# A change to a kernel

A Trainium2 kernel in raw Bass. Each change is traced through the code before it is run; then its result is given, and at the end why.

## The inputs

From the reference program:

~~~python
D_MODEL = 1024
BATCH = 1
SEQ = 512
DEPTH = 1
MEM_LEN = 256
HEAD_DIM = 64
CHUNK = 128
A_GROUPS = 4
A_WIDTH = D_MODEL // 2
A_GROUP_W = A_WIDTH // A_GROUPS
SWA_HEADS = 4
SWA_KV_HEADS = 2
SWA_WIDTH = SWA_HEADS * HEAD_DIM
SWA_KV_WIDTH = SWA_KV_HEADS * HEAD_DIM
WINDOW = 128
MEM_HEADS = 4
MEM_WIDTH = MEM_HEADS * HEAD_DIM
MIX_WIDTH = A_WIDTH + SWA_WIDTH + MEM_WIDTH
IN_WIDTH = 2 * A_WIDTH + SWA_WIDTH + 2 * SWA_KV_WIDTH + MEM_WIDTH + MIX_WIDTH
N_BUCKETS = 32
MAX_DISTANCE = 128
EPS = 1e-6
NEG = -1e30
CHUNK_2 = 64
Q_BLOCK = 128
N_HEADS = 16
N_KV_HEADS = 4
ROPE_DIM = HEAD_DIM // 4
ROPE_THETA = 500000.0
IDX_HEADS = 8
IDX_DIM = 64
TOPK_MAX = 256
SSD_D_INNER = 2 * D_MODEL
SSD_HEAD_DIM = 64
SSD_HEADS = SSD_D_INNER // SSD_HEAD_DIM
SSD_GROUPS = 4
SSD_STATE = 128
SSD_CONV = 4
SSD_XBC = SSD_D_INNER + 2 * SSD_GROUPS * SSD_STATE
N_EXPERT_GROUPS = 4
EXPERTS_PER_GROUP = 8
EXPERT_TOPK = 2
EXPERT_HIDDEN = 256
Q_W = N_HEADS * HEAD_DIM
IN_PROJ_W = sum(SPLITS)
def setup_inputs(seed=0):
    out = dict(first_inputs(seed))
    for name, value in second_inputs(seed + 1).items():
        if name != "x":
            out[name + "_2"] = value
    return out
def setup_inputs(seed=0):
    import zlib
    import numpy as np
    out = dict(_drawn_inputs(seed))
    spreads = {}
    factors = {'mem_norm_g': 4.134,
     'v_norm_b': 4.674,
     'attn_sinks': 4.891,
     'attn_norm_2': 2.69,
     'q_norm_2': 8.0,
     'k_norm_2': 7.108,
     'idx_k_norm_2': 5.445,
     'conv_b_2': 2.752,
     'ssd_norm_2': 3.827,
     'ffn_norm_2': 2.819,
     'b_route_group_2': 4.547,
     'b_route_expert_2': 5.974,
     'd_skip_2': 2.997}
    for name, (base, spread) in spreads.items():
        noise = np.random.default_rng([zlib.crc32(name.encode()), seed]).standard_normal(out[name].shape)
        drawn = base * np.exp(spread * noise) if base else spread * noise
        out[name] = __import__('jax').numpy.asarray(drawn.astype(out[name].dtype))
    for name, factor in factors.items():
        out[name] = (out[name] * factor).astype(out[name].dtype)
    return out
~~~

## The kernel

This version passes the check below. Parts that the changes do not touch are left out, as marked.

~~~python
from contextlib import ExitStack
import numpy as np
import concourse.bass as bass
from concourse import mybir
F32 = mybir.dt.float32
F32R = mybir.dt.float32r
ALU = mybir.AluOpType
ACT = mybir.ActivationFunctionType
AX = mybir.AxisListType
P = 128
S = 512
D = 1024
TT = S // P
KC = D // P
HALF = KC // 2
# ... lines 16 to 18 left out
HD = 64
# ... lines 20 to 33 left out
BANKS = 4
ALL = (0, 1, 2, 3)
class Turns:
# ... lines 37 to 39 left out
    def take(self, banks=None):
        s = self.k % 2
        self.k += 1
        if banks is None:
            self.whole(self.k)
        return s
# ... lines 46 to 53 left out
    def see(self):
        s = self.k % 2
        self.k += 1
        self.eng.wait_ge(self.full, self.k)
        return s
    def skip(self, n=1):
        self.k += n
# ... lines 61 to 95 left out
def program(nc, d, out):
# ... lines 97 to 101 left out
    mT_dram = nc.dram_tensor("merged_scratch", [P, KC, S], F32, kind="Internal").ap()
    gates_dram = [nc.dram_tensor(f"gate_scratch{i}", [P, 4, 512], F32, kind="Internal").ap() for i in range(5)]
    e_gate, e_up, e_down = (d[n][0].rearrange("g e k n -> (g e) k n") for n in ("w_gate_2", "w_up_2", "w_down_2"))
    with ExitStack() as ctx:
        def sb(name, shape, dt=F32):
            return ctx.enter_context(nc.sbuf_tensor(name, shape, dt))
        def sem(name):
            return ctx.enter_context(nc.semaphore(name))
        ident, tri, flip, ones = (sb(n, [P, P]) for n in ("ident", "tri", "flip", "ones"))
# ... lines 111 to 118 left out
        ffn_kp = sb("ffn_kp", [P, KC])
# ... lines 120 to 123 left out
        w_rt = sb("w_rt", [P, KC, 36])
        st = sb("st", [P, 10, 64])
# ... lines 126 to 128 left out
        ps = [ctx.enter_context(nc.psum_tensor(f"ps{i}", [P, 4, 512], F32)) for i in range(2)]
# ... lines 130 to 138 left out
        def at(name, kib, shape, dt=F32):
            size = int(np.prod(shape[1:])) * 4
            assert kib * 1024 + size <= ARENA * 1024, name
            return nc.alloc_sbuf_tensor_at(name, shape, dt, offset=base + int(kib * 1024))
        xres = at("xres", 0, [P, TT, D])
        hi = at("hi", 118, [P, KC, S], F32R)
        lo = at("lo", 134, [P, KC, S], F32R)
# ... lines 146 to 152 left out
        yT = at("yT", 32, [P, KC, S])
# ... lines 154 to 157 left out
        zT = at("zT", 64, [P, KC, S])
# ... lines 159 to 167 left out
        sg = at("sg", 0, [P, KC, S])
        qt = at("qt", 16, [P, TT, 1024])
        yah = at("yah", 16, [P, KC, S], F32R)
        iqt, iqT = at("iqt", 32, [P, TT, 512]), at("iqT", 40, [P, 4, S])
        yal = at("yal", 32, [P, KC, S], F32R)
# ... lines 173 to 178 left out
        dtt = at("dtt", 0, [P, 8, TT, 32])
        sqr, rel = at("sqr", 92, [P, TT, 512]), [at("rel0", 100, [P, 4, 512]), at("rel1", 68, [P, 4, 512])]
        score, ikT = at("score", 108, [P, 3, 512]), at("ikT", 114, [P, S])
        smt = at("smt", 116, [P, TT, SMALL])
        small = at("small", 108, [SMALL, S])
        ws_hi, ws_lo = at("ws_hi", 56, [P, 2, HALF, SMALL], F32R), at("ws_lo", 60, [P, 2, HALF, SMALL], F32R)
        mT = at("mT", 100, [P, KC, S])
        xd, xe = at("xd", 0, [P, 32, HD]), at("xe", 8, [P, 32, HD])
        yoff = at("yoff", 104, [P, 32, HD])
        xtok = at("xtok", 16, [P, TT, 2048])
        bT, cT, btok = at("bT", 48, [P, 4, S]), at("cT", 56, [P, 4, S]), at("btok", 64, [P, TT, 512])
        cpad = at("cpad", 72, [P, 4, 3 + S])
        xsT = [at("xsT0", 80.125, [P, 4, S]), at("xsT1", 88.25, [P, 4, S])]
        decay = at("decay", 72, [P, 32, P])
        state = at("state", 88.25, [P, 2048])
        cb = at("cb", 96.25, [P, 4, P])
        dts = at("dts", 98.25, [P, 3, TT, 32])
        z_first = at("z_first", 100, [P, TT, 512])
        gate_early, gate_next = at("gate_early", 60, [P, 4, 512]), at("gate_next", 40, [P, 4, 512])
        gate_out = [at(f"gate_out{i}", 100 + 4 * i, [P, TT, 256]) for i in range(1)]
        acs_rows = at("acs_rows", 114, [P, S])
        acs = at("acs", 116, [P, 4, TT, 32])
        mask_r, ident_r = at("mask_r", 112, [P, P], F32R), at("ident_r", 112.5, [P, P], F32R)
        sgb = at("sgb", 72, [P, KC, S])
        sz = [at(f"sz{g}", k, [P, TT, 512]) for g, k in enumerate((64, 48, 56, 88.25))]
        both = at("both", 64, [P, 4, 512])
        junk3 = at("junk3", 96.25, [P, 512])
        hT = [at(f"hT{i}", k, [P, HALF, S]) for i, k in enumerate((166, 182))]
        xn2, junk4 = at("xn2", 150, [P, TT, D]), at("junk4", 16, [P, D])
        rt = at("rt", 174, [P, 14, TT, 36])
        hot, cnt = at("hot", 134, [P, 2, TT, N_EXP]), at("cnt", 135, [P, 8, 32])
        ends = at("ends", 136, [P, 2 * OVER_PAIRS, N_EXP])
        hot_r, hot_c = at("hot_r", 138, [P, 2 * TT, P], F32R), at("hot_c", 142, [P, 2 * TT, PAIRS], F32R)
        over_c = at("over_c", 142.5, [P, 2 * TT, OVER_PAIRS], F32R)
        pos = at("pos", 143, [P, 8, 2 * TT])
        steps8, starts = at("steps8", 143.5, [P, 8]), at("starts", 143.5625, [P, OVER_PAIRS])
        rowc = at("rowc", 143.75, [P, N_EXP])
# ... lines 216 to 222 stand in the diff
        w_dn = [at(f"w_dn{i}", k, [P, 2, D]) for i, k in enumerate((38, 62, 86, 110, 134, 158))]
        xg = [at(f"xg{i}", k, [P, D]) for i, k in enumerate((190, 194, 182))]
        yg = [at(f"yg{i}", k, [P, D]) for i, k in enumerate((166, 170, 174))]
        back = at("back", 22, [P, 2 * TT, D])
        def q_factors(b):
            first = 16 * query_block(b) + 4 * (b % 4)
            return st[:, 8, first:first + 4]
        def gain(name, k):
            return cols[:, ROWS_A[name] + k:ROWS_A[name] + k + 1]
        x_in, mem_in, par_in, more_in = sem("x_in"), sem("mem_in"), sem("par_in"), sem("more_in")
        w_in_sem = [sem("w_even_in"), sem("w_odd_in")]
        w_split = sem("w_split")
        w_used = sem("w_used")
        bank_full = sem("bank_full")
        ya_split = sem("ya_split")
        turn_full = sem("turn_full")
        turn_free = [sem("turn_free0"), sem("turn_free1")]
        cols_ready, setup_done = sem("cols_ready"), sem("setup_done")
        rms_ready, rows_ready = sem("rms_ready"), sem("rows_ready")
        tile_ready, root_ready, unit_ready, tile_rows = (sem(n) for n in ("tile_ready", "root_ready", "unit_ready", "tile_rows"))
        hi_ready, lo_ready = sem("hi_ready"), sem("lo_ready")
        brow_ready, bias_out, bias_in = sem("brow_ready"), sem("bias_out"), sem("bias_in")
        wspT_ready, u_ready, v_ready, v_normed = sem("wspT_ready"), sem("u_ready"), sem("v_ready"), sem("v_normed")
        ya_ready, y1_gated = sem("ya_ready"), sem("y1_gated")
        qkv1_ready, mkv_ready, z1_ready = sem("qkv1_ready"), sem("mkv_ready"), sem("z1_ready")
        max_ready, exp_ready = sem("max_ready"), sem("exp_ready")
        s_full, s_free, t_full, v_full = (sem(n) for n in ("s_full", "s_free", "t_full", "v_full"))
        pT_ready = [sem("pT_ready_first"), sem("pT_ready_second")]
        den_ready, r_full, share_ready = sem("den_ready"), sem("r_full"), sem("share_ready")
        y_made, yah_ready = sem("y_made"), sem("yah_ready")
        ss_ready = sem("ss_ready")
        wo_ready, wo_tile, x1_saved, x1_back = sem("wo_ready"), sem("wo_tile"), sem("x1_saved"), sem("x1_back")
        post_root, small_turned = sem("post_root"), sem("small_turned")
        iq_ready, small_ready, kv_ready, q_ready = sem("iq_ready"), sem("small_ready"), sem("kv_ready"), sem("q_ready")
        iq_rows, k_rows, q_rows = sem("iq_rows"), sem("k_rows"), sem("q_rows")
        iqT_ready, kT_ready, qT_ready, rel_ready = sem("iqT_ready"), sem("kT_ready"), sem("qT_ready"), sem("rel_ready")
        sq_q_ready, sq_q_used = sem("sq_q_ready"), sem("sq_q_used")
        sq_ready, rel_used, sga_ready = sem("sq_ready"), sem("rel_used"), sem("sga_ready")
        conv_in, conv_out, xs_ready, xtok_ready = sem("conv_in"), sem("conv_out"), sem("xs_ready"), sem("xtok_ready")
        dt_step, dt_act = sem("dt_step"), sem("dt_act")
        acs_ready, e_ready, m_ready = sem("acs_ready"), sem("e_ready"), sem("m_ready")
        xd_ready, xe_ready, st_ready = sem("xd_ready"), sem("xe_ready"), sem("st_ready")
        mT_saved, mT_back, ssd_done, sgb_back = sem("mT_saved"), sem("mT_back"), sem("ssd_done"), sem("sgb_back")
        sz_back = [sem(f"sz_back{g}") for g in range(3)]
        gate_saved = [sem(f"gate_saved{i}") for i in range(7)]
        acs_copied = sem("acs_copied")
# ... lines 269 to 275 stand in the diff
        turned, xT_ready, gu_done, sa_ready, act_ready = (sem(n) for n in ("turned", "xT_ready", "gu_done", "sa_ready", "act_ready"))
        act_turned, actT_ready, dn_done, y_ready = (sem(n) for n in ("act_turned", "actT_ready", "dn_done", "y_ready"))
        back_in = [sem(f"back_in{t}") for t in range(TT)]
        out_ready = sem("out_ready")
        out_done = sem("out_done")
        mT_ready = sem("mT_ready")
        yal_ready = sem("yal_ready")
        JOBS = 38
        LO_CHUNKS = 6 * KC + HALF
        JOB_MQ, JOB_SMALL, JOB_Z = 4, 9, 27
        job_ends = []
        pieces = {}
        chunks_done = [0]
        block = ctx.enter_context(nc.Block())
        params = [
            (ident[:], d["c_ident"]),
            (rows_b[:], d["conv_w_2"][0].rearrange("k (c p) -> (k c) p", p=P)),
        ]
        for name, key in (("pre", "pre_norm_g"), ("mem", "mem_norm_g"), ("attn", "attn_norm_2"), ("ffn", "ffn_norm_2"),
                          ("ssd", "ssd_norm_2"), ("conv_b", "conv_b_2")):
            v = d[key][0].rearrange("(c p) -> c p", p=P)
            params.append((rows_a[ROWS_A[name]:ROWS_A[name] + v.shape[0], :], v))
        PARAMS = 16 * len(params)
        more_params = [
            (tri[:], d["c_tri"]), (flip[:], d["c_flip"]), (bucket[:], d["c_bucket"]), (outside[:], d["c_outside"]),
            (relb[:], d["rel_bias"]), (wsp[:], d["w_spatial"][0].rearrange("g t s -> t g s")),
            (cos[:], d["c_cos"].rearrange("(t p) f -> p t f", p=P)), (sin[:], d["c_sin"].rearrange("(t p) f -> p t f", p=P)),
            (order[:], d["c_order"]), (iota[:], d["c_iota"]), (token[:], d["c_token"]),
            (ffn_kp[:], d["ffn_norm_2"][0].rearrange("(p k) -> p k", p=P)),
            (w_rt[:, :, 0:4], d["w_route_group_2"][0].rearrange("(k p) n -> p k n", p=P)),
            (w_rt[:, :, 4:36], d["w_route_expert_2"][0].rearrange("(k p) n -> p k n", p=P)),
        ]
        for dst, v in ((v_g[:], d["v_norm_g"][0]), (v_b[:], d["v_norm_b"][0]), (post_g[:], d["post_norm_g"][0]),
                       (b_s[:], d["b_spatial"][0].rearrange("g t -> (g t)")),
                       (sinks[:], d["attn_sinks"][0]), (q_g[:], d["q_norm_2"][0]), (k_g[:], d["k_norm_2"][0]),
                       (ik_g[:], d["idx_k_norm_2"][0]), (dt_b[:], d["dt_bias_2"][0]), (a_log[:], d["a_log_2"][0]),
                       (d_skip[:], d["d_skip_2"][0]), (b_rt[:, 0:4], d["b_route_group_2"][0]),
                       (b_rt[:, 4:36], d["b_route_expert_2"][0])):
# ... lines 314 to 317 left out
        for half in range(2):
# ... lines 319 to 321 left out
        def _(sp):
# ... lines 323 to 352 left out
            for h in range(2):
                rows = slice(512 * h, 512 * (h + 1))
# ... lines 355 to 431 left out
        def _(pe):
            turns = Turns(pe, turn_full, turn_free)
# ... lines 434 to 437 left out
            everything = slice(None)
# ... lines 439 to 443 left out
            def half_ends(last, half):
                last.then_inc(w_used if half == 0 else turn_full, 1)
# ... lines 446 to 449 left out
            def job(banks=None):
                s = turns.take(banks)
# ... lines 452 to 456 left out
            def feature_chunks(x=x_parts, chunks=4, n=S, more=None, ready=None, banks=None):
                s, turn = job(banks)
                for half in range(2):
                    b = weights()
                    for m in range(chunks):
                        if half == 0 and m in (banks or ()):
                            turns.bank(m, turn)
                        for k in range(HALF):
# ... lines 465 to 468 left out
                            last = matmul3(pe, ps[s][:, m, 0:n], w, parts(x, everything, HALF * half + k, slice(0, n)),
# ... lines 470 to 481 left out
            def token_chunks(x=x_parts, n=512, tiles=range(TT), ready=None, banks=None):
                s, turn = job(banks)
                for half in range(2):
                    b = weights()
                    for t in tiles:
                        if half == 0 and t in (banks or ()):
                            turns.bank(t, turn)
                        for k in range(HALF):
                            if ready is not None and t == 0 and HALF * half + k >= ready[0]:
                                pe.wait_ge(lo_ready, ready[1] + HALF * half + k + 1)
                            last = matmul3(pe, ps[s][:, t, 0:n],
                                           parts(x, everything, HALF * half + k, slice(P * t, P * (t + 1))),
                                           parts(w_parts, everything, b, k, slice(0, n)),
# ... lines 495 to 501 left out
            def tokens_by_tile():
                s, _ = job()
                for half in range(2):
                    b = weights()
                    for t in range(TT):
                        for k in range(HALF):
                            last = matmul3(pe, ps[s][:, t, :], parts(x_parts, everything, HALF * half + k, slice(P * t, P * (t + 1))),
                                           parts(w_parts, everything, b, k, slice(0, 512)),
# ... lines 510 to 513 left out
            def turn_rows(rows, tiles=range(TT), chunks=KC):
                for c0 in range(0, chunks, 4):
                    s = turns.take(ALL if c0 else None)
                    for c in range(4):
                        if c0:
                            turns.bank(c, turns.k)
                        for t in tiles:
                            last = pe.transpose(ps[s][:, c, P * t:P * (t + 1)], rows(t, c0 + c), ident[:])
                    last.then_inc(turn_full, 1)
            def turn_units(rows, unit, tiles=range(TT)):
                for c0 in (0, 4):
                    s = turns.take()
# ... lines 526 to 528 left out
                    last.then_inc(turn_full, 1)
            def turn_tiles(unit, base):
                sets = [turns.take(), None]
# ... lines 532 to 538 left out
                sets[1] = turns.take()
                turn(0, 1)
                for t in range(1, TT):
                    pe.wait_ge(unit_ready, base + t + 1)
                    for i in range(2):
                        last = turn(t, i)
                        if t == TT - 1:
                            last.then_inc(turn_full, 1)
            pe.wait_ge(par_in, PARAMS)
            s = turns.take()
            pe.transpose(ps[s][:, 0, 0:N_ROWS_A], rows_a[:], ident[0:N_ROWS_A, 0:N_ROWS_A])
            pe.transpose(ps[s][:, 0, N_ROWS_A:N_ROWS_A + N_ROWS_B], rows_b[:], ident[0:N_ROWS_B, 0:N_ROWS_B])\
                .then_inc(turn_full, 1)
# ... lines 552 to 554 left out
            def mem_values(s, b, half):
                for t in range(2):
                    for k in range(HALF):
                        last = matmul3(pe, ps[s][:, 2 + t, 0:MEM],
                                       parts(x_parts, everything, HALF * half + k, slice(P * t, P * (t + 1))),
                                       parts(w_parts, everything, b, k, slice(256, 512)),
# ... lines 561 to 566 left out
            def swa_values(s, b, half):
                for t in range(TT):
                    for k in range(HALF):
                        last = matmul3(pe, ps[s][:, 3, P * t:P * (t + 1)],
                                       parts(x_parts, everything, HALF * half + k, slice(P * t, P * (t + 1))),
                                       parts(w_parts, everything, b, k, slice(384, 512)),
                                       half == 0 and k == 0 and t == 0, half == 1 and k == HALF - 1 and t == TT - 1)
                return last
            features(chunks=3, more=swa_values, ready=KC)
            pe.wait_ge(more_in, MORE_PARAMS)
            s = turns.take()
            pe.matmul(ps[s][0:4, 1, 0:384], relb[:], bucket[:], start=True, stop=True)
            for g in range(4):
                last = pe.transpose(ps[s][:, 2, P * g:P * (g + 1)], wsp[:, g, :], ident[:])
            last.then_inc(turn_full, 1)
# ... lines 582 to 585 left out
            s = turns.take()
            for h in range(4):
                last = pe.matmul(ps[s][:, h, 0:256], flip[:], bias_r[:, h, :], start=True, stop=True)
            last.then_inc(turn_full, 1)
            pe.wait_ge(v_normed, 1)
            pe.wait_ge(wspT_ready, 1)
            s = turns.take()
# ... lines 593 to 596 left out
            last.then_inc(turn_full, 1)
            features()
            def attention(batches, scores, values, nkb, pr, pT, base, inputs, beside=None, deep=1):
# ... lines 600 to 615 left out
                for i in range(1, batches + 2):
# ... lines 617 to 631 left out
                    if 0 <= b < batches:
                        for half in range(2):
# ... lines 634 to 642 left out
                            for h in (2 * half, 2 * half + 1):
                                for kb in range(nkb(b)):
                                    last = pe.transpose(p_t[:, h % 2, P * kb:P * (kb + 1)],
                                                        pr(b)[:, h, P * kb:P * (kb + 1)], ident[:])
# ... lines 647 to 652 left out
                        for h in range(4):
                            lanes = slice(HD * (h % 2), HD * (h % 2 + 1))
                            last = pe.matmul(p_r[lanes, P * (h // 2):P * (h // 2 + 1)], sm[:, 5, b % 4, h:h + 1].broadcast_to([P, HD]),
                                             ident[:], start=True, stop=True)
# ... lines 657 to 661 left out
            def scores1(b, s):
                n = b % 4
                for h in range(4):
                    lanes = slice(HD * (h % 2), HD * (h % 2 + 1))
# ... lines 666 to 686 left out
            tokens(ready=(HALF, 2 * KC - HALF))
            tokens_by_tile()
            turn_tiles(unit_a, 0)
            s = turns.take()
            for half in range(2):
                b = weights()
                for k in range(HALF):
                    pe.wait_ge(lo_ready, 2 * KC + HALF + HALF * half + k + 1)
                    last = matmul3(pe, ps[s][0:SMALL, 0, :], parts((ws_hi, ws_lo), everything, b, k),
                                   parts(x_parts, everything, HALF * half + k, everything), half == 0 and k == 0, half == 1 and k == HALF - 1)
            last.then_inc(turn_full, 1)
            tokens(tiles=range(1, TT))
            pe.wait_ge(small_turned, 1)
            s = turns.take()
            for t in range(TT):
                last = pe.transpose(ps[s][:, 3, SMALL * t:SMALL * (t + 1)], small[:, P * t:P * (t + 1)], ident[0:SMALL, 0:SMALL])
            last.then_inc(turn_full, 1)
            s = turns.take(ALL)
# ... lines 705 to 710 left out
            for c in range(4):
                for t in range(1, TT):
                    pe.transpose(ps[s][:, c, P * t:P * (t + 1)], iqt[:, t, P * c:P * (c + 1)], ident[:])
            pe.wait_ge(iq_rows, 2)
            for t in range(TT):
                last = pe.transpose(ps[s][:, t, 0:P], ikt[:, t, :], ident[:])
            last.then_inc(turn_full, 1)
# ... lines 718 to 720 left out
            for n in range(1, TT):
                for h4 in range(1 if n == 1 else 2):
                    s = turns.take(ALL if h4 else None)
                    for h in range(8 if n == 1 else 4):
                        i = 4 * h4 + h
                        lanes = slice(HD * (i % 2), HD * (i % 2 + 1))
# ... lines 727 to 731 left out
                    last.then_inc(turn_full, 1)
# ... lines 733 to 736 left out
            s = turns.take()
            for c in range(2):
                for t in range(TT):
                    last = pe.transpose(ps[s][:, c, P * t:P * (t + 1)], kvt[:, t, P * c:P * (c + 1)], ident[:])
            last.then_inc(turn_full, 1)
# ... lines 742 to 745 left out
            def scores2(b, s):
                n, g = query_block(b), b % 4
                for h in range(4):
                    lanes = slice(HD * (h % 2), HD * (h % 2 + 1))
# ... lines 750 to 765 left out
            def turn_back(n):
                pe.wait_ge(xs_ready, n)
                s = turns.take()
                src = bT if n == 1 else xsT[(n - 3) % 2]
                for t in range(TT):
                    for c in range(4):
                        last = pe.transpose(ps[s][:, t, P * c:P * (c + 1)], src[:, c, P * t:P * (t + 1)], ident[:])
                last.then_inc(turn_full, 1)
# ... lines 774 to 780 left out
            s = turns.take()
            for c in range(TT):
                pe.matmul(ps[s][:, 0, 64 * c:64 * c + 32], tri[:], dts[:, 1, c, :], start=True, stop=True)
                pe.matmul(ps[s][:, 0, 64 * c + 32:64 * c + 64], ones[:], dts[:, 1, c, :], start=True, stop=True)
            for c in range(TT):
                for q in range(4):
                    last = pe.matmul(ps[s][32 * q:32 * (q + 1), 1, P * c:P * (c + 1)], dts[:, 1, c, :], tri[:], start=True, stop=True)
            last.then_inc(turn_full, 1)
            tokens()
            turn_back(6)
            def products(c):
                tok = slice(P * c, P * (c + 1))
                s = turns.take(ALL)
                turns.bank(0, turns.k)
                for g in range(4):
                    last = pe.matmul(ps[s][:, 0, P * g:P * (g + 1)], bT[:, g, tok], cT[:, g, tok], start=True, stop=True)
                last.then_inc(turn_full, 1)
            def spread(c, half):
                s = turns.take(ALL)
                for b in range(4):
                    turns.bank(b, turns.k)
                    pe.matmul(ps[s][:, b, :].rearrange("p (h l) -> p h l", h=4), ident_r[:], bc(mask_r[:], 1, 4), start=True, stop=False)
                for j in range(4):
                    for b in range(4):
                        rows = slice(32 * b, 32 * (b + 1))
                        pick = 32 * b + 16 * half + 4 * b + j
                        last = pe.matmul(ps[s][:, b, P * j:P * (j + 1)], ident[rows, pick:pick + 1].broadcast_to([32, P]),
                                         acs_rows[rows, P * c:P * (c + 1)], start=False, stop=(j == 3))
                last.then_inc(turn_full, 1)
            products(0)
            pe.wait_ge(acs_copied, 1)
            pe.wait_ge(acs_ready, 1)
            for c in range(TT):
                tok = slice(P * c, P * (c + 1))
                for half in range(2):
                    spread(c, half)
                tokens(n=256, banks=ALL)
                pe.wait_ge(m_ready, 4 * (c + 1))
# ... lines 819 to 826 stand in the diff
                    s = turns.take()
                    for g in range(4):
                        last = pe.matmul(ps[s][:, g, :], cT[:, g, tok], state[:, 512 * g:512 * (g + 1)], start=True, stop=True)
                    last.then_inc(turn_full, 1)
                if c < TT - 1:
                    products(c + 1)
                    if c == TT - 2:
                        pe.drain().then_inc(bT_done, 1)
                    pe.wait_ge(xe_ready, c + 1)
                    s = turns.take(ALL)
                    for g in range(4):
                        turns.bank(g, turns.k)
                        last = pe.matmul(ps[s][:, g, :], btok[:, c, P * g:P * (g + 1)], xe[:, 8 * g:8 * (g + 1), :],
                                         start=True, stop=True)
                    last.then_inc(turn_full, 1)
                    if c == TT - 2:
                        pe.drain().then_inc(btok_done, 1)
            tokens()
            for r in range(2):
                pe.wait_ge(y_rows, r + 1)
                turn_units(lambda t, c: xtok[:, t, 1024 * r + P * c:1024 * r + P * (c + 1)], lambda t, c: unit_s[r][:, TT * (c // 4) + t, :])
                features(ready=(3 + r) * KC + HALF)
                features()
            tokens(ready=(0, 5 * KC + HALF))
            def turn_tile(t, s):
                pe.wait_ge(tile_ready, TT + t + 1)
                for c in range(KC):
                    last = pe.transpose(ps[s][:, 2 * (t % 2) + c // 4, P * (c % 4):P * (c % 4 + 1)], xres[:, t, P * c:P * (c + 1)], ident[:])
                return last
            s, _ = job()
            for half in range(2):
                b = weights()
                for t in range(TT):
                    if (half, t) == (1, TT - 1):
                        early = turns.take()
                        turn_tile(0, early).then_inc(x2_turned, 1)
                    for k in range(HALF):
                        last = matmul3(pe, ps[s][:, t, :], parts(x_parts, everything, HALF * half + k, slice(P * t, P * (t + 1))),
                                       parts(w_parts, everything, b, k, slice(0, 512)),
                                       half == 0 and k == 0, half == 1 and k == HALF - 1)
                    if half == 1 and t < TT - 1:
                        last.then_inc(wo_tile, 1)
                half_ends(last, half)
            turn_tile(1, early).then_inc(turn_full, 1)
            s = turns.take()
            turn_tile(2, s).then_inc(x2_turned, 1)
            turn_tile(3, s).then_inc(turn_full, 1)
            s = turns.take()
            for t in range(TT):
                pe.wait_ge(h_dve, (1, 2, 2, 3)[t])
# ... lines 877 to 889 stand in the diff
            for back_by in range(TT + 1):
                some = picks[:, TT - back_by:2 * TT + 1 - back_by, :].rearrange("p t e -> p (t e)")
                last = pe.matmul(ps[s][:, 0, 0:N_EXP * (TT + 1)], tri_r[:] if back_by == 0 else ones_r[:], some,
                                 start=(back_by == 0), stop=(back_by == TT))
            last.then_inc(turn_full, 1)
            pe.wait_ge(rt_step, 3)
            s = turns.take()
            for i in range(2 * TT):
                last = pe.matmul(ps[s][:, 0, 0:PAIRS], hot_r[:, i, :], hot_c[:, i, :], start=(i == 0), stop=(i == 2 * TT - 1))
            last.then_inc(turn_full, 1)
            p_gu, p_act, p_rows, p_dn = ps[0][:, 0, :], ps[0][:, 1, 0:2 * P], ps[0][:, 2:4, :], ps[1][:, 0:2, :]
            halves = (slice(0, CAP), slice(CAP, P))
            def buffers(s):
                return (4, 5) if s % 3 == 2 else (2 * (s % 3), 2 * (s % 3) + 1)
            def turn_slot(s):
                if s > 0:
                    pe.wait_ge(xT_ready, s)
                pe.wait_ge(xg_in[s % 3], 16 * (s // 3 + 1))
                for k in range(KC):
                    last = pe.transpose(p_rows[:, k // 4, P * (k % 4):P * (k % 4 + 1)], xg[s % 3][:, k:D:KC], ident[:])
                last.then_inc(turned, 1)
            def project(s):
                for b in buffers(s):
                    pe.wait_ge(gu_in[b], 32 * (s // 3 + 1))
                for k in range(KC):
                    for h, b in zip(halves, buffers(s)):
                        last = pe.matmul(p_gu[h], xT[:, k, h], w_gu[b][:, :, k, :], start=(k == 0), stop=(k == KC - 1))
                last.then_inc(gu_done, 1)
            def down(s):
                pe.wait_ge(actT_ready, s + 1)
                for b in buffers(s):
                    pe.wait_ge(dn_in[b], 16 * (s // 3 + 1))
                if s > 0:
                    pe.wait_ge(y_ready, s)
                for c in range(2):
                    for f in range(2):
                        for h, b in zip(halves, buffers(s)):
# ... lines 927 to 930 left out
            for s in range(STEPS):
# ... lines 932 to 937 left out
                if s == 0:
# ... lines 939 to 941 left out
                    last.then_inc(over_made, 1)
# ... lines 943 to 947 left out
                for f in range(2):
                    last = pe.transpose(p_act[:, P * f:P * (f + 1)], act[:, f:HID:2], ident[:])
# ... lines 950 to 952 left out
        def _(pool):
# ... lines 954 to 960 left out
            def split_job(i, n=512, before=0):
                for b in range(2):
# ... lines 963 to 965 left out
                    else:
                        pool.wait_ge(turn_full, job_ends[i - before - 1])
# ... lines 968 to 989 left out
            pool.wait_ge(turn_full, job_ends[JOBS - 2])
# ... lines 991 to 1018 left out
            pool.wait_ge(over_ready, 1)
# ... lines 1020 to 1033 left out
        def _(act_eng):
            A = act_eng
            turns = Turns(A, turn_full, turn_free)
# ... lines 1037 to 1044 left out
            def high_parts(name, first=0, n=S, chunks=KC):
# ... lines 1046 to 1085 left out
            turns.skip()
# ... lines 1087 to 1104 left out
            turns.skip()
# ... lines 1106 to 1116 left out
            turns.skip(2)
# ... lines 1118 to 1257 left out
            turns.skip(2)
# ... lines 1259 to 1293 left out
            turns.skip()
# ... lines 1295 to 1298 left out
            for c in range(TT):
                for half in range(2):
                    s = turns.see()
                    for h in range(16):
                        hh = 16 * half + h
                        last = A.activation(decay[:, hh, :], ps[s][:, h // 4, P * (h % 4):P * (h % 4 + 1)], ACT.Exp,
# ... lines 1305 to 1311 left out
                turns.skip(1 + (c > 0) + 2 * (c < TT - 1))
# ... lines 1313 to 1316 left out
                                 accum_out=st[:, 0, 32 + 4 * g + t:33 + 4 * g + t])
                    A.drain()
            def roots(r):
                k = 32 + 8 * r
                A.activation(st[:, 1, k:k + 8], st[:, 0, k:k + 8], ACT.Sqrt, scale=1.0 / 512, bias=st[:, 9, 0:1]).then_inc(rms_ready, 1)
            squares(0)
            squares(1)
            roots(0)
            s = turns.see()
            A.activation(sz[3][:], ps[s][:], ACT.Silu).then_inc(sz_ready, 1)
            A.drain().then_inc(turn_free[s], BANKS)
            high_parts("ssd")
            squares(2)
            squares(3)
            roots(1)
            turns.skip(2)
            high_parts("ssd", first=KC)
            turns.skip(2)
            for c0 in (0, 4):
                A.wait_ge(mT_ready, 1 + c0 // 4)
                if c0 == 0:
                    A.wait_ge(w_used, JOBS - 3)
                A.activation(hi[:, c0:c0 + 4, :], mT[:, c0:c0 + 4, :], ACT.Copy, scale=0.5).then_inc(hi_ready, 4)
            turns.skip(2)
            for t in range(TT):
                A.wait_ge(tile_ready, TT + t + 1)
                A.activation(junk4[:], xres[:, t, :], ACT.Square, accum_out=st[:, 0, 16 + t:17 + t])
                A.drain()
            turns.skip()
            A.wait_ge(w_split, 2 * JOBS)
            A.wait_ge(x2_turned, 2)
            s = turns.next_set()
            for i in range(2):
                last = A.activation(hT[i][:, :, 2 * P:3 * P], ps[s][:, i, :].rearrange("p (c n) -> p c n", c=HALF), ACT.Copy)
            last.then_inc(h_act, 1)
            s = turns.see()
            A.activation(hT[0][:, :, 3 * P:4 * P], ps[s][:, 2, :].rearrange("p (c n) -> p c n", c=HALF), ACT.Copy).then_inc(h_act, 1)
            A.activation(st[:, 1, 16:20], st[:, 0, 16:20], ACT.Sqrt, scale=1.0 / D, bias=st[:, 9, 0:1]).then_inc(root_ready, 1)
# ... lines 1355 to 1361 stand in the diff
            def evacuate(s):
                A.wait_ge(dn_done, s + 1)
                if s >= 3:
                    A.wait_ge(y_out[s % 3], 16 * (s // 3))
                A.activation(yg[s % 3][:].rearrange("p (c n) -> p c n", c=2), ps[1][:, 0:2, :], ACT.Copy).then_inc(y_ready, 1)
            for s in range(STEPS):
                A.wait_ge(gu_done, s + 1)
                if s > 0:
                    A.wait_ge(act_ready, s)
                A.activation(sa[:], ps[0][:, 0, 0:HID], ACT.Silu).then_inc(sa_ready, 1)
                if s > 0:
                    evacuate(s - 1)
                A.wait_ge(act_turned, s + 1)
                A.activation(actT[:].rearrange("p f n -> p (f n)"), ps[0][:, 1, 0:2 * P], ACT.Copy).then_inc(actT_ready, 1)
            evacuate(STEPS - 1)
        @block.vector
        def _(V):
            turns = Turns(V, turn_full, turn_free)
            his = [0]
            def units(dst, n, count, k):
                V.wait_ge(rms_ready, count)
                V.reciprocal(st[:, 2, k:k + n], st[:, 1, k:k + n])
                V.drain()
                return V.tensor_tensor(dst[:], bc(ident[:], 1, n), bc(st[:, 2, k:k + n], 2, P), ALU.mult)
            def low_parts(name, first=0, n=S, chunks=KC):
                for c0 in range(0, chunks, 4):
                    s = turns.see()
                    for c in range(4):
                        his[0] += 1
                        V.wait_ge(hi_ready, his[0])
                        V.scalar_tensor_tensor(lo[:, c0 + c, 0:n], ps[s][:, c, 0:n], gain(name, first + c0 + c),
                                                      hi[:, c0 + c, 0:n].bitcast(F32), ALU.mult, ALU.subtract).then_inc(lo_ready, 1)
                    V.drain().then_inc(turn_free[s], BANKS)
            def rope(x, heads, tiles=range(TT), tables=None):
                some = slice(tiles[0], tiles[-1] + 1)
                a, b = x[:, :, :, 0:8], x[:, :, :, 8:16]
                c_a, s_a, c_b, s_b = (bc(tables[:, i, some] if tables is not None else (cos, sin)[i % 2][:, some], 2, heads) for i in range(4))
                a_s, b_s_ = (rot[:, i, some, 0:8 * heads].rearrange("p t (h f) -> p t h f", h=heads) for i in range(2))
# ... lines 1400 to 1417 left out
            turns.skip()
            low_parts("pre")
            turns.skip()
# ... lines 1421 to 1423 left out
            V.tensor_tensor(w_rt[:], w_rt[:], bc(cols[:, ROWS_A["ffn"]:ROWS_A["ffn"] + KC], 2, 36), ALU.mult)
# ... lines 1425 to 1433 left out
            turns.skip()
# ... lines 1435 to 1454 left out
            turns.skip(2)
# ... lines 1456 to 1469 left out
            turns.skip(2)
# ... lines 1471 to 1522 left out
            turns.skip()
            s = turns.next_set()
            def unit_tile(dst, t, k, base):
# ... lines 1526 to 1528 left out
                V.tensor_scalar(dst[:, t, :], ident[:], st[:, 2, k + t:k + t + 1], None, ALU.mult).then_inc(unit_ready, 1)
# ... lines 1530 to 1550 left out
            turns.skip(2)
            V.wait_ge(iq_ready, 1)
            rope(iqt[:, 1:TT].rearrange("p t (h d) -> p t h d", h=8), 8, range(1, TT)).then_inc(iq_rows, 1)
            turns.skip()
# ... lines 1555 to 1576 left out
            turns.skip()
# ... lines 1578 to 1589 left out
            turns.skip(1)
# ... lines 1591 to 1593 left out
            for n in range(1, TT):
                w = P * (n + 1)
                row = score[:, n - 1, 0:w]
                for h4 in range(1 if n == 1 else 2):
                    turns.skip()
# ... lines 1599 to 1611 left out
                if n < TT - 1:
                    turns.skip()
# ... lines 1614 to 1628 left out
            turns.skip(4)
# ... lines 1630 to 1634 left out
            turns.skip(3)
            for i in range(16 + 3):
# ... lines 1637 to 1653 left out
                if b >= 0:
                    nn, g = query_block(b), b % 4
                    V.wait_ge(yah_ready, b + 1)
                    o = (slice(None), slice(2 * g, 2 * g + 2), slice(P * nn, P * (nn + 1)))
# ... lines 1658 to 1679 left out
            turns.skip()
# ... lines 1681 to 1712 left out
            turns.skip(9)
# ... lines 1714 to 1722 left out
            V.tensor_copy(ident_r[:], ident[:])
            V.drain().then_inc(acs_ready, 1)
            turns.skip(2)
# ... lines 1726 to 1739 left out
            for c in range(TT):
                V.tensor_tensor(xd[:], heads(c), bc(dts[:, 0, c, :], 2, HD), ALU.mult).then_inc(xd_ready, 1)
                turns.skip(3)
                for g in range(4):
                    V.wait_ge(e_ready, 4 * c + 2 + g)
                    m = decay[:, 8 * g:8 * g + 8, :]
                    V.tensor_tensor(m, m, bc(cb[:, g, :], 1, 8), ALU.mult).then_inc(m_ready, 1)
                V.drain()
                V.tensor_tensor(xe[:], xd[:], bc(acs[:, 1, c, :], 2, HD), ALU.mult).then_inc(xe_ready, 1)
# ... lines 1749 to 1753 left out
                for g in range(BANKS):
                    lanes = slice(512 * g, 512 * (g + 1))
# ... lines 1756 to 1762 left out
                if c < TT - 1:
# ... lines 1764 to 1768 left out
                    for g in range(BANKS):
                        lanes = slice(512 * g, 512 * (g + 1))
# ... lines 1771 to 1780 left out
            turns.skip(1)
# ... lines 1782 to 1796 left out
            for r in range(2):
                if r == 1:
                    low_parts("ssd", first=KC)
# ... lines 1800 to 1809 left out
                        V.scalar_tensor_tensor(lo[:, 4 * c:4 * c + 4], mT[:, 4 * c:4 * c + 4], 0.5, hi[:, 4 * c:4 * c + 4].bitcast(F32),
                                               ALU.mult, ALU.subtract).then_inc(lo_ready, HALF)
            V.wait_ge(x1_back, 16)
            s = turns.see()
            V.tensor_tensor(xres[:, :, 0:512], xres[:, :, 0:512], ps[s][:], ALU.add)
            V.drain().then_inc(turn_free[s], BANKS)
            s = turns.next_set()
            def residual(t):
                if t < TT - 1:
                    V.wait_ge(wo_tile, TT + t)
                else:
                    turns.see()
                V.tensor_tensor(xres[:, t, 512:D], xres[:, t, 512:D], ps[s][:, t, :], ALU.add).then_inc(tile_ready, 1)
            def features_of(t, p):
                for i in range(2):
                    last = V.tensor_copy(hT[i][:, :, P * t:P * (t + 1)], p[:, 2 * (t % 2) + i, :].rearrange("p (c n) -> p c n", c=HALF))
                return last
            for t in range(3):
                residual(t)
            V.wait_ge(w_split, 2 * JOBS)
            V.wait_ge(x2_turned, 1)
            features_of(0, ps[1 - s]).then_inc(h_dve, 1)
            residual(3)
            V.drain().then_inc(turn_free[s], BANKS)
            s = turns.see()
            features_of(1, ps[s]).then_inc(h_dve, 1)
            V.drain().then_inc(turn_free[s], BANKS)
            s = turns.see()
            V.tensor_copy(hT[1][:, :, 3 * P:4 * P], ps[s][:, 3, :].rearrange("p (c n) -> p c n", c=HALF)).then_inc(h_dve, 1)
            V.wait_ge(h_act, 2)
            V.drain().then_inc(turn_free[s], BANKS)
            V.wait_ge(root_ready, TT + 1)
            V.reciprocal(st[:, 2, 16:20], st[:, 1, 16:20]).then_inc(unit_ready, 1)
            V.tensor_copy(tri_r[:], tri[:])
            V.tensor_scalar(picks[:, 0:TT, :].rearrange("p t e -> p (t e)"), ones[:], 0.0, None, ALU.mult)
            V.tensor_scalar(picks[:, 2 * TT, :], ones[:, 0:N_EXP], 0.0, None, ALU.mult)
            V.tensor_copy(ones_r[:], ones[:])
            V.tensor_scalar(steps8[:], iota[:, 1:9], float(CAP), None, ALU.mult)
            V.tensor_scalar(starts[:], iota[:, 0:OVER_PAIRS], float(P), None, ALU.mult)
# ... lines 1849 to 1857 stand in the diff
            V.tensor_tensor(logits, logits, bc(b_rt[:], 1, TT), ALU.add)
            V.drain()
            def first_max(hot, x, m, key, n):
                V.tensor_tensor(hot, x, bc(m, 2, n), ALU.is_equal)
                V.drain()
                V.tensor_tensor(hot, hot, bc(order[:, 0:n], 1, TT), ALU.mult)
                V.drain()
                V.tensor_reduce(key, hot, AX.X, ALU.max)
                V.drain()
                V.tensor_tensor(hot, hot, bc(key, 2, n), ALU.is_equal)
                V.drain()
            gl, ge, ghot = rt[:, 0, :, 0:4], rt[:, 1, :, 0:4], rt[:, 2, :, 0:4]
            gm, gs, m1, m2, key, p1 = (rt[:, 3, :, i] for i in range(6))
            e_in, hot1, hot2 = rt[:, 4, :, 0:8], rt[:, 5, :, 0:8], rt[:, 6, :, 0:8]
            V.tensor_reduce(gm, gl, AX.X, ALU.max)
            V.drain()
            first_max(ghot, gl, gm, key, 4)
            per_group = rt[:, 7, :, 0:32].rearrange("p t (g e) -> p t g e", g=4)
            V.tensor_tensor(per_group, rt[:, 0, :, 4:36].rearrange("p t (g e) -> p t g e", g=4), bc(ghot, 3, 8), ALU.mult)
            V.drain()
            V.tensor_reduce(e_in, per_group.rearrange("p t g e -> p t e g"), AX.X, ALU.add)
            V.drain()
            V.tensor_reduce(m1, e_in, AX.X, ALU.max)
            V.drain()
            first_max(hot1, e_in, m1, key, 8)
            rest = rt[:, 9, :, 0:8]
            V.scalar_tensor_tensor(rest, hot1, NEG, e_in, ALU.mult, ALU.add)
            V.drain()
            V.tensor_reduce(m2, rest, AX.X, ALU.max)
            V.drain()
            first_max(hot2, rest, m2, key, 8)
            for k, h in enumerate((hot1, hot2)):
                V.tensor_tensor(hot[:, k].rearrange("p t (g e) -> p t g e", g=4), bc(ghot, 3, 8), bc(h, 2, 4), ALU.mult)
            V.drain()
            V.tensor_tensor(picks[:, TT:2 * TT, :], hot[:, 0], hot[:, 1], ALU.add).then_inc(rt_step, 1)
            V.tensor_tensor(ge, gl, bc(gm, 2, 4), ALU.subtract)
            V.tensor_tensor(rt[:, 8, :, 0], m2, m1, ALU.subtract)
            V.drain().then_inc(rt_step, 1)
# ... lines 1896 to 1988 left out
            for s in range(STEPS):
# ... lines 1990 to 1996 left out
                if s == 0:
                    V.wait_ge(over_made, 1)
                    table(PAIRS, OVER_PAIRS, p_over).then_inc(over_ready, 1)
# ... lines 2000 to 2016 left out
~~~

## The check

Each version is built for the chip and then run in the instruction-level simulator with its race detector on. The run must end, and the outputs must be finite and agree with the reference within bounds. A version can fail by a data race, a semaphore race, a deadlock, NaN or inf, wrong values, a read of memory that it has not written, or a refusal by the build. The simulator fills memory that was never written with NaN and refuses most reads of bytes that still belong to an earlier tile.

## Change 1, to the kernel above

~~~diff
--- before.py
+++ after.py
@@ -216,7 +216,6 @@
         tabf = at("tabf", 144, [P, 4, STEPS])
         picks = at("picks", 144.5, [P, 2 * TT + 1, N_EXP], F32R)
         tri_r, ones_r = at("tri_r", 146, [P, P], F32R), at("ones_r", 146.5, [P, P], F32R)
-        lgT = at("lgT", 147, [36, S])
         xT = at("xT", 16, [P, KC, P])
         sa, act, actT = at("sa", 20, [P, HID]), at("act", 21, [P, HID]), at("actT", 189, [P, 2, P])
         w_gu = [at(f"w_gu{i}", k, [P, 2, KC, HID]) for i, k in enumerate((22, 46, 70, 94, 118, 142))]
@@ -269,7 +268,7 @@
         btok_done, bT_done = sem("btok_done"), sem("bT_done")
         mT_half, sz_ready, gated, y_rows = sem("mT_half"), sem("sz_ready"), sem("gated"), sem("y_rows")
         rt_step, rt_act = sem("rt_step"), sem("rt_act")
-        x2_turned, h_dve, h_act, lg_ready, over_made, over_ready = (sem(n) for n in ("x2_turned", "h_dve", "h_act", "lg_ready", "over_made", "over_ready"))
+        x2_turned, h_dve, h_act, over_made, over_ready = (sem(n) for n in ("x2_turned", "h_dve", "h_act", "over_made", "over_ready"))
         rows_saved, table_ready = sem("rows_saved"), sem("table_ready")
         xg_in, y_out = ([sem(f"{n}{i}") for i in range(3)] for n in ("xg_in", "y_out"))
         gu_in, dn_in = ([sem(f"{n}{i}") for i in range(6)] for n in ("gu_in", "dn_in"))
@@ -819,8 +818,9 @@
                 pe.wait_ge(xd_ready, c + 1)
                 s = turns.take()
                 for h in range(32):
-                    last = pe.matmul(ps[s][:, h // 8, HD * (h % 8):HD * (h % 8 + 1)], decay[:, h, :], xd[:, h, :],
-                                     start=True, stop=True)
+                    for l in (slice(0, HD), slice(HD, P)):
+                        last = pe.matmul(ps[s][l, h // 8, HD * (h % 8):HD * (h % 8 + 1)], decay[:, h, l], xd[:, h, :],
+                                         start=True, stop=True)
                 last.then_inc(turn_full, 1)
                 if c > 0:
                     pe.wait_ge(st_ready, c)
@@ -877,13 +877,10 @@
                 if t > 1:
                     pe.wait_ge(h_act, t - 1)
                 for k in range(KC):
-                    last = pe.matmul(ps[s][0:36, 0, P * t:P * (t + 1)], w_rt[:, k, :], hT[k // HALF][:, k % HALF, P * t:P * (t + 1)],
-                                     start=(k == 0), stop=(k == KC - 1))
-            last.then_inc(turn_full, 1)
-            pe.wait_ge(lg_ready, 1)
-            s = turns.take()
-            for t in range(TT):
-                last = pe.transpose(ps[s][:, t, 0:36], lgT[:, P * t:P * (t + 1)], ident[0:36, 0:36])
+                    for half in range(2):
+                        tok = slice(P * t + HD * half, P * t + HD * (half + 1))
+                        last = pe.matmul(ps[s][HD * half:HD * (half + 1), t, 0:36], hT[k // HALF][:, k % HALF, tok], w_rt[:, k, :],
+                                         start=(k == 0), stop=(k == KC - 1))
             last.then_inc(turn_full, 1)
             pe.wait_ge(rt_step, 1)
             s = turns.take()
@@ -1355,7 +1352,7 @@
             A.wait_ge(unit_ready, TT + 1)
             for t in range(TT):
                 A.activation(xn2[:, t, :], xres[:, t, :], ACT.Copy, scale=st[:, 2, 16 + t:17 + t]).then_inc(tile_rows, 1)
-            turns.skip(4)
+            turns.skip(3)
             A.wait_ge(rt_step, 2)
             A.activation(rt[:, 1, :, 0:4], rt[:, 1, :, 0:4], ACT.Exp)
             A.activation(rt[:, 8, :, 0:1], rt[:, 8, :, 0:1], ACT.Exp).then_inc(rt_act, 1)
@@ -1849,9 +1846,6 @@
             V.memset(rowc[:].rearrange("p (q o) -> p q o", o=2)[:, :, 0], -1.0)
             V.memset(rowc[:].rearrange("p (q o) -> p q o", o=2)[:, :, 1], float(CAP - 1))
             s = turns.see()
-            V.tensor_copy(lgT[:], ps[s][0:36, 0, :]).then_inc(lg_ready, 1)
-            V.drain().then_inc(turn_free[s], BANKS)
-            s = turns.see()
             logits = rt[:, 0]
             V.tensor_tensor(logits, ps[s][:, :, 0:36], bc(st[:, 2, 16:20], 2, 36), ALU.mult)
             V.drain().then_inc(turn_free[s], BANKS)
~~~

### Trace

1. The hunks, in order.
 - SBUF: the `lgT` tensor at 147 KiB, `[36, S]`, goes.
 - Semaphores: `lg_ready` goes.
 - PE, SSD: each `decay` x `xd` matmul is cut into two of 64 output partitions, in the bank `h // 8` of the turn's set.
 - PE, router: 36-row logits in bank 0 plus a transpose turn become token-major matmuls into bank `t`, columns 0:36, in two 64-partition halves. One turn and the `lg_ready` wait go.
 - ACT: `turns.skip(4)` becomes `turns.skip(3)`.
 - Vector: the copy to `lgT`, its `V.drain().then_inc(turn_free[s], BANKS)` and one `turns.see()` go.

2. Are the SSD halves the same product? For h = 0, l = 0:64, the stationary operand is `decay[:, 0, 0:64]` ([128, 64]), the moving one is `xd[:, 0, :]` ([128, 64]), and the output is `ps[s][0:64, 0, 0:64]`. The second half writes partitions 64:128 from columns 64:128. For h = 17 the bank is 2, columns 64:128; for h = 31 it is bank 3, columns 448:512. All 128 rows are written for each head. Every matmul has `start=True, stop=True`, so nothing has to survive a cleared bit. The increment stays on the last matmul, and the Trainium skill's TensorE page states that matmuls complete in program order. Values match.

3. Do the router halves accumulate correctly? For t = 0, k = 0, half 0 starts on partitions 0:64 of bank 0, then half 1 starts on 64:128 of the same bank. The Trainium skill's PSUM page makes the cleared region the bank times the written 32-partition quadrants: quadrants 0 and 1, then 2 and 3. The second start does not clear the first group's bits. k = 1..7 accumulate; t = 3 uses bank 3. The output is tokens by 36, as `hT[...][:, k, tok]` is [128 features, 64 tokens] and `w_rt[:, k, :]` is [128, 36]. Column tiles at 0 and 64 are legal starts, and the reader's `ps[s][:, :, 0:36]` finds every element written. The layout is right.

4. Are `hT` bytes ready? The loop waits `h_dve` to 1, 2, 2, 3 and `h_act` to 1 and 2 for t = 2 and 3. `h_act` = 1 covers columns 256:384 of both tensors; `h_act` = 2 with `h_dve` = 3 covers columns 384:512. The waits still stand ahead of their matmuls.

5. Do the turns still balance? PE had logits, transpose, picks and pairs: four; it now has three. ACT skips three. Vector loses one `see`, and its removed drain released exactly the removed turn's set. Parity flips for picks and pairs, and each side takes it from its own counter. The fixed `ps[0]`/`ps[1]` uses in the expert loop begin with `turn_slot(0)`, which waits for `xg_in[0]`; the gather's index chain and `p_over` lie in left-out lines. No printed line shows a mismatch.

6. What went away with the Vector block? Besides the copy, a `V.drain()` went. Which writes before it are read after it? The multiply now first after the wait is `V.tensor_tensor(logits, ps[s][:, :, 0:36], bc(st[:, 2, 16:20], 2, 36), ALU.mult)`. It reads `st[:, 2, 16:20]`, 4 floats on each partition.

7. Who writes those bytes? `V.reciprocal(st[:, 2, 16:20], st[:, 1, 16:20]).then_inc(unit_ready, 1)`, on the same engine. Between it and the multiply stand, after the change: the copy to `tri_r`, two zeroings of `picks`, the copy to `ones_r`, `steps8`, `starts`, two memsets of `rowc`, and `turns.see()`. The printed lines run to 1848 and the hunk starts at 1849, so this stretch is complete. It has no `V.drain()` and no Vector wait on `unit_ready`. Before the change, the drain after the `lgT` copy stood between the two.

8. Could the `turn_full` wait carry the order instead? PE would have to pass something after the reciprocal before ending the logits turn. PE's waits there are the take of the set, `h_dve` up to 3 and `h_act` up to 2. Call the last output job's set A. The early turn takes B, tiles 2 and 3 take A, logits take B. B was released by the drain after `features_of(1, ps[s])`, which precedes the reciprocal. `h_dve` = 3 comes from the hT copy, also ahead of it, and `h_act` = 2 comes from ACT before `root_ready`. None of these follows the reciprocal.

9. Does another engine relay it? `unit_ready` reaches ACT, through `A.wait_ge(unit_ready, TT + 1)`, and ACT then increments `tile_rows`. PE does not wait for `tile_rows` in the printed logits sequence. So no chain from the reciprocal comes back to Vector before the multiply.

10. Does program order on Vector suffice? The Trainium skill's VectorE page warns that a same-engine read-after-write is not made safe by the engine's own pipeline flush, and that the compiler treats it as needing a semaphore. It also measured one intervening op as enough to remove stale data, so on silicon the seven or so ops between would likely hide it. That is a timing observation, not an ordering. The kernel itself drains between dependents, as in `units`: reciprocal, `V.drain()`, then the multiply by `st[:, 2, ...]`. A detector that goes by drains and semaphores sees an unordered write and read of `st[:, 2, 16:20]`.

11. The remaining dependents: `picks`, `steps8`, `starts` and `rowc` are written before the logits drain that stays after the multiply, so their later Vector readers are covered by it. PE reads `tri_r`, `ones_r` and `picks` after `rt_step`, which is incremented after several drains. Only the reciprocal's result is exposed.

12. Weighing: layout, accumulation groups, quadrants and turn counts hold. The one fault is the removed drain, which leaves the Vector multiply reading `st[:, 2, 16:20]` with nothing ordering it after the reciprocal. This is independent of schedule for a race detector, and values would probably still be right. The forecast is a data race reported in SBUF on `st`, between these two Vector instructions.

Verdict before the run: it fails with a data race (chance of passing: 10 in 100).

### Result

The version failed with a data race.

~~~text
RaceCondition: Single-core race (core 0)
READ(st) without proper synchronization with prior op WRITE(st) which is DVE instruction #776, but this READ is only synchronized with DVE instructions through #775.
Prior Instruction I-11039 : DVE Reciprocal wait:S[root_ready]>=5 out=[dt.float32@st_set+144:[[640, 128], [1, 4]]] in=[dt.float32@st_set+80:[[640, 128], [1, 4]]]  update:S[unit_ready]++1
Current Instruction I-11049 : DVE TensorTensor wait:S[turn_full]>=93 out=[dt.float32@rt_152_set:[[2016, 128], [1, 144]]] in=[dt.float32@ps0_set:[[2048, 128], [512, 4], [1, 36]], dt.float32@st_set+144:[[640, 128], [1, 4], [0, 36]]] op=AluOpType.mult 
~~~

## Trying a fix

Step 7 found this fault. The message's WRITE is DVE instruction #776, the `V.reciprocal` into `st[:, 2, 16:20]` (`st_set+144`); the READ is the `ALU.mult` of `logits`, waiting for `turn_full` at 93 and ordered only through #775. A `V.drain()` between the two has to return.

~~~diff
--- before.py
+++ after.py
@@ -1846,4 +1846,5 @@
             V.memset(rowc[:].rearrange("p (q o) -> p q o", o=2)[:, :, 0], -1.0)
             V.memset(rowc[:].rearrange("p (q o) -> p q o", o=2)[:, :, 1], float(CAP - 1))
+            V.drain()
             s = turns.see()
             logits = rt[:, 0]
~~~

The drain stands after the reciprocal and before the multiply, so the read of `st[:, 2, 16:20]` is ordered as the removed drain ordered it. It increments nothing, so no count moves, and it takes no space. What remains is a second fault hidden by the first: the parity of the later turns against the fixed `ps[0]` and `ps[1]` of the expert loop, whose guards are partly in left-out lines. Chance of passing: 77 in 100.

The patched version passed the check.

The pass confirms that ordering the reciprocal before the multiply closes the race, and that the later turns hold in the simulator; it does not test the matmul hunks one by one, and the patched version was not run on a chip. The patch cures the fault and keeps the whole change. The multiply now also follows the eight independent writes; a drain directly after `V.reciprocal` would leave those out.

## Why change 1 failed

The rule is the one that step 10 takes from the VectorE page: the pipeline flush does not make a same-engine read-after-write safe; it needs a semaphore or similar order. Before the change, the `V.drain()` behind the `lgT` copy gave that order. On a chip the harm is unclear: the page measured stale per-partition scalars with nothing between, and none with one intervening op; here several intervene.

The trace in hindsight. The forecast before the run was right. Steps 6 to 9 decided it and hold: the removed drain, the writer of `st[:, 2, 16:20]`, and no relay through PE or ACT. Step 5's doubt about left-out turn users is eased by the patched version, which keeps those turn counts and passed in the simulator.

To carry over. When a block is deleted for the data it moved, list every earlier write on that engine that its drain also ordered, and find, before each same-engine read of those bytes, another drain or a wait for an increment that is ordered after the write. A wait such as the one in `turns.see()` here, whose increment does not follow the write, does not count.
